# A change to a kernel

A Trainium2 kernel in raw Bass. Each change is traced through the code before it is run; then its result is given, and at the end why.

## The inputs

From the reference program:

~~~python
D_MODEL = 1024
BATCH = 1
SEQ = 256
DEPTH = 2
HEAD_DIM = 64
N_MOBA_HEADS = D_MODEL // (2 * HEAD_DIM)
N_DSA_HEADS = D_MODEL // (2 * HEAD_DIM)
MOBA_WIDTH = N_MOBA_HEADS * HEAD_DIM
DSA_WIDTH = N_DSA_HEADS * HEAD_DIM
MIX_WIDTH = MOBA_WIDTH + DSA_WIDTH
ROPE_THETA = 500000.0
ROPE_DIM = HEAD_DIM // 4
MOBA_BLOCK = 256
MOBA_TOPK = 3
MOBA_Q_CHUNK = 32
N_IDX_HEADS = 8
IDX_DIM = 64
DSA_TOPK = 256
DSA_Q_CHUNK = 64
D_FF = 2816
CONV_WIDTH = 3
NORM_EPS = 1e-6
N_MOD = 6
PROJ_WIDTH = 3 * MOBA_WIDTH + 3 * DSA_WIDTH + N_IDX_HEADS * IDX_DIM + IDX_DIM + N_IDX_HEADS
D_MIX = D_MODEL
S5_WIDTH = D_MIX // 2
S5_GROUP_CH = 16
S5_GROUPS = S5_WIDTH // S5_GROUP_CH
S5_STATE = 64
S5_CHUNK = 128
GLA_WIDTH = D_MIX - S5_WIDTH
GLA_HEADS = 4
GLA_DK = GLA_WIDTH // 2
GLA_HEAD_K = GLA_DK // GLA_HEADS
GLA_HEAD_V = GLA_WIDTH // GLA_HEADS
GLA_GATE_RANK = 16
GLA_GATE_TAU = 16.0
GLA_CHUNK = 64
IN_COLS = S5_WIDTH + 2 * GLA_DK + 2 * GLA_WIDTH + GLA_GATE_RANK
N_EXPERTS = 8
def setup_inputs(seed=0):
    out = dict(first_inputs(seed))
    for name, value in second_inputs(seed + 1).items():
        if name != "x":
            out[name + "_2"] = value
    return out
def setup_inputs(seed=0):
    import zlib
    import numpy as np
    out = dict(_drawn_inputs(seed))
    spreads = {}
    factors = {'g_post_mix': 3.225,
     'g_pre_ffn': 2.961,
     'b_conv': 3.409,
     'g_post_ffn': 4.053,
     'mod_b_2': 3.206,
     's5_lam_re_2': 64.0,
     's5_lam_im_2': 33.832,
     's5_log_dt_2': 35.912,
     's5_b_re_2': 35.408,
     's5_b_im_2': 54.616,
     's5_c_re_2': 43.696,
     's5_c_im_2': 38.544,
     's5_b_glu_2': 64.0,
     'gla_b_alpha_2': 8.0,
     'gla_head_gain_2': 5.808,
     'ln_mix_b_2': 2.721,
     'moe_b_router_2': 5.621,
     'ln_ffn_b_2': 2.839}
    for name, (base, spread) in spreads.items():
        noise = np.random.default_rng([zlib.crc32(name.encode()), seed]).standard_normal(out[name].shape)
        drawn = base * np.exp(spread * noise) if base else spread * noise
        out[name] = jnp.asarray(drawn.astype(out[name].dtype))
    for name, factor in factors.items():
        out[name] = (out[name] * factor).astype(out[name].dtype)
    return out
~~~

## The kernel

This version passes the check below. Parts that the changes do not touch are left out, as marked.

~~~python
import math
import numpy as np
import concourse.bass as bass
from concourse import mybir
F32 = mybir.dt.float32
F32R = mybir.dt.float32r
U8 = mybir.dt.uint8
ALU = mybir.AluOpType
ACT = mybir.ActivationFunctionType
AX = mybir.AxisListType
P = 128
D = 1024
S = 256
NT = S // P
KD = D // P
# ... lines 16 to 23 left out
FF = (2816, 2816, 3584, 3584)
NE = 8
# ... lines 26 to 31 left out
SLOTS = 7
REGION = 20224
SLOT = KD * CW
# ... lines 35 to 50 left out
MW = 2 * CW
GROUPS = FF[3] // MW
CAP = P
OVER = 32
EXTRA = 2 * S // (CAP + 1)
TURNS = NE + EXTRA
assert S <= 2 * CAP
TURN = []
# ... lines 59 to 63 left out
STEP = {what: j for j, what in enumerate(TURN)}
TURNED = {STEP["gate", 1, 1]: 0, STEP["down", GROUPS - 2, 0]: GROUPS - 1} | {STEP["down", g - 1, 1]: g for g in range(1, GROUPS - 1)}
# ... lines 66 to 71 stand in the diff
assert CHUNKS % SLOTS == 0
def by_pool(j):
# ... lines 74 to 116 left out
        self.count, self.at, self.owner = {}, {}, {}
    def of(self, engine):
        return Done(self, engine)
    def until(self, *event):
        return self.sems[event[0]], self.known[event]
    def within(self, r, back, *event):
        name = event[0]
        each = self.known["each", name]
        return self.sems[name], r * each + max(self.known[event] - back * each, 0)
class Done:
    def __init__(self, signals, engine):
        self.signals, self.engine, self.last = signals, engine, None
    def begin(self):
        self.before = dict(self.signals.count)
    def end(self, *names):
        for n in names:
            self.signals.at["each", n] = self.signals.count[n] - self.before.get(n, 0)
# ... lines 134 to 137 left out
        s.at[event] = s.count[name]
# ... lines 139 to 144 left out
        assert event not in s.at, event
        s.count[name] = s.count.get(name, 0) + 16
        s.at[event] = s.count[name]
# ... lines 148 to 155 left out
    kind, l, _, g = key[:4]
    if kind == "down":
        return ("pe_used", "down", l, 0, g)
    return ("pe_tile", "up", l, 0, 2 * g + 1) if key[4] else ("pe_used", "up", l, g)
# ... lines 160 to 211 left out
def program(nc, A, out, sems, known):
    sig = Signals(sems, known)
    until, within = sig.until, sig.within
    sb = lambda name, cols, dt=F32: nc.alloc_sbuf_tensor(name, [P, cols], dt)[:, :]
    parts = {}
    def sb_split(name, cols):
        t = sb(name, cols)
        parts[name] = nc.alloc_sbuf_tensor_at(name + "_part", [P, cols], F32R, offset=nc.sbuf_base - 4 * cols)
        return t
    def split(ap):
        return bass.AP(parts[ap.tensor.name], ap.offset, ap.ap)
    def whole(ap):
        return split(ap).bitcast(F32)
    plan = chunk_plan()
    where = {key: i for i, (key, _) in enumerate(plan)}
    x = sb("x", NT * D).rearrange("p (t d) -> p t d", t=NT)
# ... lines 228 to 234 stand in the diff
    mod_acc = sb("mod_acc", CW)
# ... lines 236 to 242 stand in the diff
    ident = sb("ident_sb", P)
    causal = sb("causal_sb", NT * S).rearrange("p (t s) -> p t s", t=NT)
# ... lines 245 to 248 left out
    before = sb("before_sb", NE * NE).rearrange("p (a b) -> p a b", a=NE)
# ... lines 250 to 262 left out
    moe = sb("moe", 12 * NE * NT).rearrange("p (v t e) -> p v t e", v=12, t=NT)
# ... lines 264 to 266 left out
        def __init__(self, at=0):
# ... lines 268 to 344 left out
    iota = cm("", n=CAP)
    xg = cm("", k=KD, n=CAP)
    xg_hi = cm("", k=KD, n=CAP)
    pick = cm("", t=NT, n=CAP)
# ... lines 349 to 352 left out
    moe_hT_hi = cm("", b=2, n=MW)
    moe_y = cm("", n=D)
    over_pick = cm("", t=NT, n=P)
    over_spread = cm("", n=S)
    over_s = cm("", n=P)
    moe_hi = [cm("", n=SLOT) for _ in range(SLOTS - 1)] + [hT.rearrange("p k s -> p (k s)")]
    place = cm("", t=NT, n=TURNS)
# ... lines 360 to 365 left out
    over_y_lo = moe_s
# ... lines 367 to 372 stand in the diff
    junk = ffn_tmp.rearrange("p b s -> p (b s)")
    level_rows = idx_r.rearrange("p b s -> p (b s)")
    psum = [nc.alloc_psum_tensor(f"bank{i}", [P, 512], F32)[:, :] for i in range(8)]
    bank_of = {}
# ... lines 377 to 429 left out
        _, k, n = source(key)
        return slot(key)[:, 0:k * n].rearrange("p (k n) -> p k n", k=k)
    def hi_part(key):
        _, k, n = source(key)
# ... lines 434 to 440 left out
        _, k, n = source(key)
# ... lines 442 to 454 left out
    with nc.Block() as block:
        @block.tensor
        def _(pe):
# ... lines 458 to 461 left out
            def bank(key, freed, among=None):
                among = among or usable[0]
                b = among[turn[0] % len(among)]
                turn[0] += 1
                if user[b]:
                    pe.wait_ge(*until(*user[b]))
                user[b] = freed
                bank_of[key] = b
                return psum[b]
            def transposes(key, freed, pieces, among=None):
                o = bank(key, freed, among)
                for c, piece in pieces:
                    m = nc.tensor.transpose(o[0:piece.shape[1], c:c + P], piece, ident)
                m.then_inc(*done("pe_tile", *key))
# ... lines 476 to 494 left out
                m.then_inc(*done("pe_tile", "columns", l, part))
# ... lines 496 to 500 left out
                m.then_inc(*done("pe_tile", "gate", l, h))
# ... lines 502 to 521 left out
                            m.then_inc(*done("pe_tile", "norm", l, stage, b))
# ... lines 523 to 539 left out
                        m.then_inc(*done("pe_tile", "norm_t", l, t, b))
# ... lines 541 to 552 left out
                        m.then_inc(*done("pe_tile", *key))
# ... lines 554 to 571 left out
                m.then_inc(*done("pe_tile", *key))
# ... lines 573 to 584 left out
                m.then_inc(*done("pe_tile", *key))
# ... lines 586 to 600 left out
                    m.then_inc(*done("pe_tile", *key))
# ... lines 602 to 623 left out
                            m.then_inc(*done("pe_tile", "idx", l, t, n))
# ... lines 625 to 650 left out
                                    m.then_inc(*done("pe_tile", "sc", l, w))
# ... lines 652 to 681 left out
                        m.then_inc(*done("pe_tile", "pv", l, u - 2))
# ... lines 683 to 736 left out
                        m.then_inc(*done("pe_tile", "y", l, "mix"))
# ... lines 738 to 759 left out
                                last.then_inc(*done("pe_tile", "up", l, 0, 2 * g + i))
# ... lines 761 to 788 left out
                                last.then_inc(*(done("pe_tile", "y", l, "ffn") if t else done("pe_used", "y", l, "ffn")))
# ... lines 790 to 817 left out
                norm_tiles(l, "mix", b_turned)
# ... lines 819 to 831 left out
                    m.then_inc(*done("pe_tile", "lg", l))
# ... lines 833 to 841 left out
                                    m.then_inc(*done("pe_tile", "bu", l, u, r))
# ... lines 843 to 864 left out
                                    m.then_inc(*done("pe_tile", "s5o", l, u))
# ... lines 866 to 905 left out
                    m.then_inc(*done("pe_tile", "glu", l, b))
# ... lines 907 to 916 left out
                        m.then_inc(*done("pe_tile", *key))
# ... lines 918 to 934 left out
                            m.then_inc(*done("pe_tile", "off", l, par))
# ... lines 936 to 948 left out
                                    m.then_inc(*done("pe_tile", "lv", l, n, par))
# ... lines 950 to 961 left out
                    m.then_inc(*done("pe_tile", "go", l, t))
# ... lines 963 to 973 left out
            def route():
# ... lines 975 to 978 left out
                for b in range(4):
                    pe.wait_ge(*until("hTd" if b % 2 else "hT", 3, "ffn", b))
# ... lines 981 to 985 left out
                    if b == 1:
                        for t in range(NT):
                            nc.tensor.matmul(halves[0][0:NE, t * P:(t + 1) * P], router_b[0:1, :], ones[0:1, :],
# ... lines 989 to 994 stand in the diff
                for t in range(NT):
                    m = nc.tensor.matmul(logits[:, t * 4 * NE:(t + 1) * 4 * NE].rearrange("p (g c) -> p g c", g=4),
                                         router_out[:, t * P:(t + 1) * P], pieces, start=True, stop=True)
# ... lines 998 to 1014 stand in the diff
                        last = nc.tensor.matmul(z_b, split(spread[:, t * P:(t + 1) * P]), split(y[:, c * 512:(c + 1) * 512]),
                                                start=y is moe_y, stop=y is moe_y_lo)
                    last.then_inc(*done(*event))
                def over_products(j, n, late=False):
# ... lines 1019 to 1021 left out
                    if not late:
                        pe.wait_ge(*loaded(("moe", 3, "wide", j), n, 1))
# ... lines 1024 to 1036 left out
                    else:
                        at = (what == "up") * P
                        for right in rights:
                            for i in range(KD // 2):
                                k = a * (KD // 2) + i
                                for q in range(4):
                                    last = nc.tensor.matmul(psum[2 + g % 2][OVER * q:OVER * (q + 1), at:at + P], over_x[:, k, :],
                                                            right[:, i, q * P:(q + 1) * P], start=k == 0 and right is rights[0],
                                                            stop=k == KD - 1 and right is rights[-1], skip_group_check=True)
# ... lines 1046 to 1051 stand in the diff
                            nc.tensor.matmul(z_b[:, k * OVER:(k + 1) * OVER], x[:, t, k * P:(k + 1) * P], over_pick[:, t, 0:OVER],
                                             start=t == 0, stop=t == NT - 1)
                    for t in range(NT):
                        m = nc.tensor.transpose(z_b[:, S + t * P:S + (t + 1) * P], over_pick[:, t, :], ident)
                    m.then_inc(*done("pe_tile", "over_picked"))
                def body(e, r):
                    now, before_ = turn_waits(e, r)
# ... lines 1059 to 1064 stand in the diff
                                pe.wait_ge(*now("moe_h", g - (1 if wide else 2)))
                            elif before_:
                                pe.wait_ge(*before_("moe_h", GROUPS - 1 - g))
                        if what == "down" and a == 0:
                            pe.wait_ge(*now("moe_hT_lo", g))
                            if g == 0 and before_:
                                pe.wait_ge(*now("moe_y_lo", 1))
                        pe.wait_ge(*now("moe_lo_pool" if by_pool(j) else "moe_lo", j))
                        wh, w = moe_parts(e, j)
                        if what == "down":
                            for i in range(2):
                                hs = slice((2 * a + i) * P, (2 * a + i + 1) * P)
                                for c in range(2):
                                    cs = slice(c * 512, (c + 1) * 512)
# ... lines 1079 to 1091 left out
                            over_products(j + 2, r).then_inc(*done("pe_tile", "over", j + 2))
                            over_products(j + 3, r).then_inc(*done("pe_tile", "over", j + 3))
# ... lines 1094 to 1096 left out
                            nc.tensor.transpose(psum[2 + f % 2][:, 0:P], over_h, ident).then_inc(*done("pe_tile", "over_turned", f))
# ... lines 1098 to 1105 left out
                        if j + wide in Z_AT and before_:
                            i = Z_AT[j + wide]
                            if i == 0:
                                pe.wait_ge(*until("dve_chain", "over_x"))
                                pe.wait_ge(*until("act_chain", "over_spread"))
                            pe.wait_ge(*(now("moe_added", i - 1) if i else now("moe_y_lo", 1)))
                            spread_y(i, "moe_z", i, e)
                        if j == (0 if wide else SPREAD_AT):
                            if e == "loop":
                                pe.wait_ge(*now("moe_added", 3))
                            for t in range(NT):
                                m = nc.tensor.transpose((turn_b if wide else z_b)[:, t * P:(t + 1) * P], pick[:, t, :], ident)
# ... lines 1118 to 1128 stand in the diff
                    nc.tensor.matmul(o[:, part * NE:(part + 1) * NE], ones, sel[:, 0, :], start=True, stop=False)
                    m = nc.tensor.matmul(o[:, part * NE:(part + 1) * NE], lhs, sel[:, 1, :], start=False, stop=True)
                m.then_inc(*done("pe_tile", "places"))
                pe.wait_ge(*until("placed"))
# ... lines 1133 to 1142 left out
                over_products(CHUNKS - 1, n, True).then_inc(*done("pe_tile", "over_done"))
# ... lines 1144 to 1150 left out
                rows_ = (slice(0, 64), slice(64, P))
# ... lines 1152 to 1162 left out
                             start=True, stop=True).then_inc(*done("pe_tile", "cT"))
# ... lines 1164 to 1172 left out
            norm_tiles(0, "mix")
# ... lines 1174 to 1208 left out
                norm_tiles(l, "ffn")
# ... lines 1210 to 1247 left out
        def _(pool):
# ... lines 1249 to 1253 left out
                nc.gpsimd.tensor_copy(eC[:, :, 0:1], s5p[:, l - 2, 1, :].unsqueeze(2)).then_inc(*done("pool_chain", l, "c0"))
                nc.gpsimd.tensor_copy(eS[:, :, 0:1], s5p[:, l - 2, 2, :].unsqueeze(2)).then_inc(*done("pool_chain", l, "s0"))
# ... lines 1256 to 1263 left out
                nc.gpsimd.tensor_tensor(oc, ca, cb, ALU.mult).then_inc(*done("pool_chain", l, k, h0, 0))
                nc.gpsimd.tensor_tensor(ta, sa, sb_, ALU.mult).then_inc(*done("pool_chain", l, k, h0, 1))
                nc.gpsimd.tensor_tensor(os_, sa, cb, ALU.mult).then_inc(*done("pool_chain", l, k, h0, 2))
                nc.gpsimd.tensor_tensor(tb, ca, sb_, ALU.mult).then_inc(*done("pool_chain", l, k, h0, 3))
                pool.wait_ge(*done.prev())
                nc.gpsimd.tensor_tensor(oc, oc, ta, ALU.subtract).then_inc(*done("pool_chain", l, k, h0, 4))
                nc.gpsimd.tensor_tensor(os_, os_, tb, ALU.add).then_inc(*done("pool_chain", l, k, h0, 5))
# ... lines 1271 to 1290 left out
            def mixture():
                def body(e, r):
                    now, _ = turn_waits(e, r)
# ... lines 1294 to 1297 left out
                                pool.wait_ge(*until("pe_tile", "over", j))
# ... lines 1299 to 1308 left out
            def rotate(l, u):
# ... lines 1310 to 1316 left out
                    pool.wait_ge(*until("pe_tile", "s5o", l, u - 4))
                nc.gpsimd.tensor_tensor(h[0], c, g[:, 0], ALU.mult).then_inc(*done("pool_chain", l, "r", u, 0))
                nc.gpsimd.tensor_tensor(p5[:, 0], s, g[:, 1], ALU.mult).then_inc(*done("pool_chain", l, "r", u, 1))
                nc.gpsimd.tensor_tensor(h[1], s, g[:, 0], ALU.mult).then_inc(*done("pool_chain", l, "r", u, 2))
                nc.gpsimd.tensor_tensor(p5[:, 1], c, g[:, 1], ALU.mult).then_inc(*done("pool_chain", l, "r", u, 3))
                pool.wait_ge(*done.prev())
                nc.gpsimd.tensor_tensor(h[0], h[0], p5[:, 0], ALU.subtract).then_inc(*done("pool_chain", l, "r", u, 4))
# ... lines 1324 to 1328 left out
            def variance(l, stage):
                power(stat[:, 58:59], l, "post", stage, 0)
# ... lines 1331 to 1343 stand in the diff
                    power(stat[:, 42 + t:43 + t], l, "post", stage, t)
# ... lines 1345 to 1348 left out
            for l in range(LAYERS):
# ... lines 1350 to 1367 left out
                elif l == 2:
# ... lines 1369 to 1376 stand in the diff
        def _(act):
            done = sig_act
            def tile(*key):
                act.wait_ge(*until("pe_tile", *key))
                return psum[bank_of[key]]
            def run(out_, in_, func, *event, **kw):
                return nc.scalar.activation(out_, in_, func, **kw).then_inc(*done(*event))
            def load(dst, src, *event):
                return act.dma_start(dst, src).then_inc(*done.dma(*event))
# ... lines 1386 to 1392 left out
            def norm_out(l, stage):
                act.wait_ge(*until("scales", l, stage))
                scale, shift = modulation(l, stage)
                for b in (0, 2):
                    p_ = tile("norm", l, stage, b)
                    for i in range(2):
                        k = 2 * b + i
                        name = ("hT", l, stage, b) if i else ("hT_half", l, stage, b)
                        run(hT[:, k, :], p_[:, i * S:(i + 1) * S], ACT.Identity, *name,
                            scale=scale[:, k:k + 1], bias=shift[:, k:k + 1])
            def norm_half(l, t):
                act.wait_ge(*until("scales", l, "mix"))
                scale, shift = modulation(l, "mix")
                for b in (0, 2):
                    act.wait_ge(*until("pe_tile", "norm_t", l, t, b))
                    p_ = psum[bank_of["norm", l, "mix", b]]
                    for i in range(2):
                        k = 2 * b + i
                        name = ("hT", l, "t", t, b) if i else ("hT_half", l, "mix", t, b)
                        run(hT[:, k, t * P:(t + 1) * P], p_[:, i * S + t * P:i * S + t * P + P], ACT.Identity, *name,
                            scale=scale[:, k:k + 1], bias=shift[:, k:k + 1])
            def norm_split(l):
                act.wait_ge(*until("scales", l, "ffn"))
                scale, shift = modulation(l, "ffn")
# ... lines 1417 to 1454 left out
                    act.wait_ge(*until("pe_tile", "in", l, PROJ_ORDER[i - len(in_hi)]))
# ... lines 1456 to 1463 left out
            def mixer_one(l):
# ... lines 1465 to 1512 left out
                for u, (g, t, n) in enumerate(UNITS1):
# ... lines 1514 to 1521 left out
                        act.wait_ge(*until("pe_tile", "pT", l, u - 2))
                    kn = (t + 1) * P
                    heads = unit_heads(t, n)
                    for i, h in enumerate(heads):
                        event = ("att_exp", l, u) if i == len(heads) - 1 else ("act_chain", l, "exp", u, i)
                        run(att_p[:, u % 2, i * kn:(i + 1) * kn], att_s[:, u % 2, i * kn:(i + 1) * kn], ACT.Exp, *event,
                            bias=att_nm[:, u, i:i + 1], accum_out=att_rs[:, g, t, h:h + 1])
# ... lines 1529 to 1538 left out
            def mixer_two(l):
# ... lines 1540 to 1570 left out
                                *(("gla_blocks", l, n, par) if last else ("act_chain", l, "block", n, par, r)))
                for n in (6, 7):
# ... lines 1573 to 1579 stand in the diff
                    run(gD[:, m % 2, :], gD[:, m % 2, :], ACT.Exp, "gla_e", l, half, scale=1.0 / 16)
                    if m == 1:
# ... lines 1582 to 1607 left out
            def load_rows(l, stage):
                if (l, stage) != (0, "mix"):
                    before_ = (l, "mix") if stage == "ffn" else (l - 1, "ffn")
                    act.wait_ge(*(until("x_gained", *before_, 1) if before_[0] >= 2 else until("x_new", *before_)))
                if l < 2:
# ... lines 1613 to 1619 stand in the diff
                    act.wait_ge(*(until("normed", l - 1, "mix", 1) if l > 2 else until("x_new", l - 1, "mix")))
                load(mod_gate[:, 0, :], b[2 * D:3 * D].partition_broadcast(P), f"gate_bias_mix{l}")
                load(mod_gate[:, 1 + l % 2, :], b[5 * D:6 * D].partition_broadcast(P), f"gate_bias_ffn{l}")
            def mixture():
                def leading_part(e, r, j):
                    key = ("moe", 3, e, j)
                    now, before_ = turn_waits(e, r)
                    act.wait_ge(*loaded(key, r, int(e == "wide")))
                    if j >= SLOTS:
                        act.wait_ge(*now("moe_used", j - SLOTS))
                    elif before_:
                        act.wait_ge(*before_("moe_used", j - SLOTS + CHUNKS))
                    hi, w = moe_parts(e, j)
                    run(split(hi), w, ACT.Copy, "moe_hi", j, e)
# ... lines 1634 to 1645 stand in the diff
                def over_silu(g):
                    if g:
                        act.wait_ge(*until("pe_tile", "over", STEP["up", g, 1]))
                        act.wait_ge(*until("dve_chain", "over_h", g - 1))
                    run(over_s, psum[2 + g % 2][:, 0:P], ACT.Silu, "act_chain", "over_silu", g)
                def body(e, r):
                    now, before_ = turn_waits(e, r)
# ... lines 1653 to 1655 left out
                    for j in range(CHUNKS):
# ... lines 1657 to 1661 left out
                        if j in silu:
                            g = silu[j]
                            act.wait_ge(*now("moe_used", STEP["gate", g, 1]))
                            if g:
                                act.wait_ge(*now("moe_h", g - 1))
                            elif before_:
                                act.wait_ge(*before_("moe_h", GROUPS - 1))
# ... lines 1669 to 1671 left out
                        if j == (3 if wide else SPREAD_AT + 3):
                            act.wait_ge(*now("moe_spread_t"))
# ... lines 1674 to 1682 stand in the diff
                            run(split(moe_hT_hi[:, g % 2, :]), psum[4], ACT.Copy, "moe_hT_hi", g, e)
                        if wide and j - 3 in OVER_H:
                            g = OVER_H[j - 3]
                            act.wait_ge(*until("pe_tile", "over_turned", g))
                            run(over_hT[:, g % 2, :], psum[2 + g % 2][:, 0:P], ACT.Copy, "act_chain", "over_hT", g)
                act.wait_ge(*until("pe_tile", "router", 1))
# ... lines 1689 to 1702 stand in the diff
                    run(split(moe_y[:, c * 512:(c + 1) * 512]), y_gated[:, c * 512:(c + 1) * 512], ACT.Copy, "moe_y_last", c)
                act.wait_ge(*until("post", 3, "ffn", "over_y", 1))
# ... lines 1705 to 1730 left out
            def ffn(l):
                groups = ffn_groups(l)
                for g in range(groups):
# ... lines 1734 to 1738 left out
                    for f in (2 * g, 2 * g + 1):
                        p_ = tile("up", l, 0, f)
                        if l < 2:
                            if g:
                                act.wait_ge(*until("up_act", l, 0, f - 2))
                            run(ffn_tmp[:, f % 2, :], p_[:, 0:S], ACT.Identity, "tap", l, f,
                                scale=col(l, "w_conv", 1, 44 + f), bias=col(l, "b_conv", 1, f))
# ... lines 1746 to 1799 left out
            for l in range(LAYERS):
# ... lines 1801 to 1812 left out
                if l < 2:
                    squares(l, "ffn", (1,))
# ... lines 1815 to 1820 stand in the diff
                    load(iota, A["const_iota"], "const_moe", 1)
# ... lines 1822 to 1827 stand in the diff
                    continue
# ... lines 1829 to 1838 left out
        def _(dve):
            done = sig_dve
            v = nc.vector
            def tile(*key):
                dve.wait_ge(*until("pe_tile", *key))
                return psum[bank_of[key]]
# ... lines 1845 to 1857 left out
            def columns_out(l, part, q0, q1):
                p_ = tile("columns", l, part)[:, 0:2 * ADA].rearrange("p (i q) -> p q i", i=2)
                bias = col(l, "b_ada" if l < 2 else "mod_b_2", 2 * (q1 - q0), 2 * q0).rearrange("p (q i) -> p q i", i=2)
                dst = mod_col[:, l % 2, 2 * q0:2 * q1].rearrange("p (q i) -> p q i", i=2)
                v.tensor_tensor(dst, p_[:, q0:q1, :], bias, ALU.add).then_inc(*done("mod_col", l, part))
            def pick_gate(l, h):
                if h >= 2:
                    dve.wait_ge(*until("pe_tile", "gate", l, h - 2))
# ... lines 1866 to 1873 left out
                v.tensor_tensor(dst, p_, dst, ALU.add).then_inc(*done("mod_gate", l, h))
# ... lines 1875 to 1905 left out
                v.tensor_scalar(xn[:, t, :], x[:, t, :], stat[:, 32 + t:33 + t], None, ALU.mult).then_inc(*done("xn", l, stage, t))
# ... lines 1907 to 2152 left out
            def last_norm(n):
# ... lines 2154 to 2169 left out
                for t, (mu, var, rs) in enumerate(columns):
                    v.scalar_tensor_tensor(xn[:, t, :], x[:, t, :], stat[:, mu:mu + 1], rows[:, 0, :], ALU.subtract, ALU.mult).then_inc(*link())
                    dve.wait_ge(*until("rstd", 3, "post", "ffn", t))
                    after()
                    for c in range(2):
                        sl = slice(c * 512, (c + 1) * 512)
                        v.scalar_tensor_tensor(x[:, t, sl], xn[:, t, sl], stat[:, rs:rs + 1], rows[:, 1, sl], ALU.mult, ALU.add)\
# ... lines 2177 to 2184 stand in the diff
                hot, mine, wide, room, ids = moe[:, 10], moe[:, 11], moe[:, 1, 0, :], moe[:, 1, 1, :], moe[:, 2, 0, :]
                v.scalar_tensor_tensor(rank_of, pl, 1.0, sel, ALU.add, ALU.mult).then_inc(*link())
                v.tensor_copy(total, p_[:, 2 * NE:3 * NE]).then_inc(*link())
                after()
                v.tensor_scalar(rank_of, rank_of, -1.0, None, ALU.add).then_inc(*done("placed"))
                after()
                v.tensor_copy(place[:, :, 0], rank_of[:, :, 0]).then_inc(*link())
# ... lines 2192 to 2265 left out
                def turn_experts():
# ... lines 2267 to 2275 left out
                    v.tensor_tensor(ids, ids, iota[:, 0:NE], ALU.add).then_inc(*link())
                    v.tensor_copy(turns[:, NE - 1:TURNS], stat[:, 52:52 + n]).then_inc(*link())
                    after()
                    v.tensor_copy(turns[:, 1:NE - 1], ids[:, 1:NE - 1]).then_inc(*link())
                    after()
# ... lines 2281 to 2287 stand in the diff
                    v.scalar_tensor_tensor(z, o, weight[:, t, at], z, ALU.mult, ALU.add).then_inc(*done(*event))
                def y_low(now, e):
                    for c in range(2):
                        cs = slice(c * 512, (c + 1) * 512)
                        dve.wait_ge(*now("moe_y", c))
                        v.tensor_tensor(split(moe_y_lo[:, cs]), psum[6 + c], whole(moe_y[:, cs]), ALU.subtract).then_inc(*done("moe_y_lo", c, e))
# ... lines 2294 to 2307 stand in the diff
                    shift = mod_col[:, 1, 24:24 + KD].unsqueeze(2).broadcast_to([P, KD, OVER])
                    v.tensor_tensor(over_x, p_, scale, ALU.mult).then_inc(*link())
                    after()
                    v.tensor_tensor(over_x, over_x, shift, ALU.add).then_inc(*done("dve_chain", "over_x"))
                def over_product(g):
                    dve.wait_ge(*until("pe_tile", "over", STEP["up", g, 1]))
                    dve.wait_ge(*until("act_chain", "over_silu", g))
# ... lines 2315 to 2317 left out
                def body(e, r):
                    now, before_ = turn_waits(e, r)
# ... lines 2320 to 2322 left out
                    for j in range(CHUNKS):
# ... lines 2324 to 2347 left out
                        if e == "first":
# ... lines 2349 to 2354 left out
                            if j == 21:
                                turn_experts()
# ... lines 2357 to 2362 stand in the diff
                            dve.wait_ge(*now("moe_spread_t"))
# ... lines 2364 to 2367 left out
                def residual(i):
# ... lines 2369 to 2373 left out
                    v.tensor_tensor(xn[:, t, sl], xn[:, t, sl], gate[:, sl], ALU.mult).then_inc(*link())
                    after()
# ... lines 2376 to 2388 stand in the diff
                    body("loop", r)
                done.end("moe_lo", "moe_added", "moe_h", "moe_hT_lo", "moe_pick_one", "moe_y_lo", "moe_xg_lo")
                body("wide", n)
                dve.wait_ge(*within(n, 1, "moe_used", CHUNKS - 1, "wide"))
                halves = [slice(c * 512, (c + 1) * 512) for c in range(2)]
                for c, cs in enumerate(halves):
                    v.tensor_tensor(y_gated[:, cs], psum[6 + c], gate[:, cs], ALU.mult).then_inc(*done("post", 3, "ffn", "y", c))
# ... lines 2396 to 2819 left out
~~~

## The check

Each version is built for the chip and then run in the instruction-level simulator with its race detector on. The run must end, and the outputs must be finite and agree with the reference within bounds. A version can fail by a data race, a semaphore race, a deadlock, NaN or inf, wrong values, a read of memory that it has not written, or a refusal by the build. The simulator fills memory that was never written with NaN and refuses most reads of bytes that still belong to an earlier tile.

## Change 1, to the kernel above

~~~diff
--- before.py
+++ after.py
@@ -66,6 +66,7 @@
 PICKED = STEP["up", GROUPS - 1, 1]
 Z_AT = {3 + i: i for i in range(4)}
 SPREAD_AT = 7
+OVER_AT = STEP["up", GROUPS - 2, 1]
 RESIDUAL_AT = {STEP["down", 1 + i, 1]: i for i in range(4)}
 OVER_H = {STEP["up", g, 0] + 2: g for g in range(GROUPS)}
 assert CHUNKS % SLOTS == 0
@@ -228,7 +229,7 @@
     xn = sb_split("xn", NT * D).rearrange("p (t d) -> p t d", t=NT)
     hT = sb_split("hT", KD * S).rearrange("p (k s) -> p k s", k=KD)
     ring = sb_split("ring", SLOTS * SLOT)
-    mod_gate = sb("mod_gate", 3 * D).rearrange("p (m d) -> p m d", m=3)
+    mod_gate = sb_split("mod_gate", 3 * D).rearrange("p (m d) -> p m d", m=3)
     mod_col = sb("mod_col", 2 * 48).rearrange("p (b c) -> p b c", b=2)
     fused = sb("fused", 2 * KD).rearrange("p (b c) -> p b c", b=2)
     scale_col = sb("scale_col", 2 * KD).rearrange("p (b c) -> p b c", b=2)
@@ -236,7 +237,7 @@
     gate_pick = sb("gate_pick", 4 * P).rearrange("p (b c) -> p b c", b=4)
     ada_rows = sb("ada_rows_sb", ADA)
     c_wide = sb("c_wide", KD * (AT + 32)).rearrange("p (k c) -> p k c", k=KD)
-    rows = sb("rows", 2 * D).rearrange("p (m d) -> p m d", m=2)
+    rows = sb_split("rows", 2 * D).rearrange("p (m d) -> p m d", m=2)
     ffn_rows = sb_split("ffn_rows", 8 * S)
     hf = ffn_rows[:, 0:4 * S].rearrange("p (b s) -> p b s", b=4)
     ffn_tmp = ffn_rows[:, 4 * S:8 * S].rearrange("p (b s) -> p b s", b=4)
@@ -367,6 +368,8 @@
     over_x = ffn_rows[:, 1024:1280].rearrange("p (k n) -> p k n", k=KD)
     over_hT = ffn_rows[:, 1280:1536].rearrange("p (b n) -> p b n", b=2)
     over_iota = gate_pick[:, 0, :]
+    xm_hi, xm_lo = mod_gate[:, 0:NT, :], rows
+    last_rows = ffn_rows.rearrange("p (m d) -> p m d", m=2)
     y_gated = xg.rearrange("p k n -> p (k n)")
     over_gated = xg_hi.rearrange("p k n -> p (k n)")[:, 0:512]
     turns = nc.alloc_sbuf_tensor("turns", [P, TURNS], mybir.dt.int32)[:, :]
@@ -989,6 +992,10 @@
                                              start=False, stop=False, skip_group_check=True)
                     if b >= 2:
                         m.then_inc(*done("pe_tile", "router", b - 2))
+                for i in range(4):
+                    c, t = i // 2, i % 2
+                    transposes(("xm", i), ("hTd", 3, "moe", i), [(q * P, hT[:, 4 * c + q, t * P:(t + 1) * P]) for q in range(4)],
+                               ((0, 1, 2, 4)[i],))
                 pe.wait_ge(*until("router_out", 1))
                 pe.wait_ge(*until("logits", 1))
                 pieces = ident.rearrange("p (g c) -> p g c", g=4)[:, :, 0:NE]
@@ -998,17 +1005,27 @@
                 m.then_inc(*done("pe_tile", "logits"))
             def mixture():
                 up_b, pick_b, y_b, turn_b, z_b = psum[0:4], psum[2:4], psum[6:8], psum[4], psum[5]
+                def gather(o, part, b, *event):
+                    for i in range(4):
+                        k = 4 * b + i
+                        for t in range(NT):
+                            m = nc.tensor.matmul(o[:, i * CAP:(i + 1) * CAP], split(part[:, t, k * P:(k + 1) * P]), split(pick[:, t, :]),
+                                                 start=t == 0, stop=t == NT - 1)
+                    m.then_inc(*done("moe_picked", *event))
                 def pick_tiles(e, r):
                     if e == "start":
-                        pe.wait_ge(*until("x_gained", 3, "mix", 1))
+                        pe.wait_ge(*until("hT", 3, "moe", 3))
+                    elif e == "first":
+                        pe.wait_ge(*until("dve_chain", "over_x"))
+                        pe.wait_ge(*until("act_chain", "over_spread"))
                     pe.wait_ge(*(until("moe_pick_one", 1, e) if r is None else within(r, 0, "moe_pick_one", 1, e)))
                     for b in range(2):
-                        for i in range(4):
-                            k = 4 * b + i
-                            for t in range(NT):
-                                m = nc.tensor.matmul(pick_b[b][:, i * CAP:(i + 1) * CAP], x[:, t, k * P:(k + 1) * P], pick[:, t, :],
-                                                     start=t == 0, stop=t == NT - 1)
-                        m.then_inc(*done("moe_picked", b, e))
+                        gather((y_b if e == "start" else pick_b)[b], xm_hi, b, b, e)
+                    if e == "start":
+                        pe.wait_ge(*until("hTd", 3, "moe", 3))
+                    gather(z_b, xm_lo, 0, 2, e)
+                    if e == "start":
+                        gather(turn_b, xm_lo, 1, 3, e)
                 def spread_y(i, *event):
                     t, c = i // 2, i % 2
                     for y in (moe_y, moe_y_lo):
@@ -1046,6 +1063,7 @@
                     return last
                 def over_picked():
                     pe.wait_ge(*until("dve_chain", "over_pick"))
+                    pe.wait_ge(*until("x_gained", 3, "mix", 1))
                     pe.wait_ge(*until("moe_spread", "first"))
                     for k in range(KD):
                         for t in range(NT):
@@ -1059,6 +1077,7 @@
                     wide = e == "wide"
                     for j, (what, g, a) in enumerate(TURN):
                         if j < 2:
+                            pe.wait_ge(*(before_("moe_xg_hi", j) if before_ else until("moe_xg_hi", j, "start")))
                             pe.wait_ge(*(before_("moe_xg_lo", j) if before_ else until("moe_xg_lo", j, "start")))
                         if what == "gate" and a == 0:
                             if g >= (1 if wide else 2):
@@ -1118,11 +1137,14 @@
                             m.then_inc(*done("moe_spread_t", e))
                         if j == PICKED and not wide:
                             pick_tiles(e, r)
-                            if e == "first":
-                                over_picked()
+                        if j == PICKED + 1 and not wide:
+                            pe.wait_ge(*now("moe_xg_hi", 0))
+                            gather(pick_b[0], xm_lo, 1, 3, e)
+                        if j == OVER_AT and e == "first":
+                            over_picked()
                 pe.wait_ge(*until("chosen"))
                 pe.wait_ge(*until("const_moe", 1))
-                o = bank(("places",), ("placed",))
+                o = bank(("places",), ("placed",), (3,))
                 sel = moe[:, 8]
                 nc.tensor.matmul(o[:, 0:NE], earlier, sel[:, 0, :], start=True, stop=True)
                 for part, lhs in ((1, earlier), (2, ones)):
@@ -1331,13 +1353,14 @@
                 power(stat[:, 14:15], l, "post", stage, 1)
             def gains(l, stage):
                 nl, nstage = (l, "ffn") if stage == "mix" else (l + 1, "mix")
+                gb_ = last_rows if (l, stage) == (3, "mix") else rows
                 pool.wait_ge(*until(f"rows_{stage}{l}", 1))
                 pool.wait_ge(*(until("hT_lo", l, 3) if (l, stage) == (2, "mix") else until("normed", l, stage, 1)))
                 for t in range(NT):
                     pool.wait_ge(*(until("pe_tile", "norm", nl, nstage, 3) if t else until("norm_turned", nl, nstage)))
-                    nc.gpsimd.tensor_tensor(x[:, t, :], x[:, t, :], rows[:, 0, :], ALU.mult).then_inc(*done("pool_chain", l, stage, "gain", t))
+                    nc.gpsimd.tensor_tensor(x[:, t, :], x[:, t, :], gb_[:, 0, :], ALU.mult).then_inc(*done("pool_chain", l, stage, "gain", t))
                     pool.wait_ge(*done.prev())
-                    nc.gpsimd.tensor_tensor(x[:, t, :], x[:, t, :], rows[:, 1, :], ALU.add).then_inc(*done("x_gained", l, stage, t))
+                    nc.gpsimd.tensor_tensor(x[:, t, :], x[:, t, :], gb_[:, 1, :], ALU.add).then_inc(*done("x_gained", l, stage, t))
             def powers(l, stage):
                 nl, nstage = (l, "ffn") if stage == "mix" else (l + 1, "mix")
                 for t in range(NT):
@@ -1369,8 +1392,10 @@
                     variance(l, "ffn")
                     gains(l, "ffn")
                 else:
+                    pool.wait_ge(*until("normed", l, "mix", 1))
+                    nc.gpsimd.memset(xn, 0.0).then_inc(*done("x_gained", l, "mix", 2))
+                    pool.wait_ge(*until("moe_used", 1, "first"))
                     gains(l, "mix")
-                    nc.gpsimd.memset(xn, 0.0).then_inc(*done("x_gained", l, "mix", 2))
                     mixture()
                     variance(l, "ffn")
         @block.scalar
@@ -1573,7 +1598,8 @@
                     token_out(n)
                 gelu(0)
                 token_out(4)
-                load_rows(l, "mix")
+                if l == 2:
+                    load_rows(l, "mix")
                 act.wait_ge(*until("gla_zero", l))
                 for m, half in enumerate([P] + LEVELS[:-1]):
                     act.wait_ge(*until("gla_d", l, half))
@@ -1613,7 +1639,7 @@
                     load(rows[:, 0, :], A["g_post_" + stage][l].partition_broadcast(P), f"rows_{stage}{l}", 0)
                 else:
                     for i, g in enumerate("gb"):
-                        load(rows[:, i, :], A[f"ln_{stage}_{g}_2"][l - 2].partition_broadcast(P), f"rows_{stage}{l}", i)
+                        load((last_rows if (l, stage) == (3, "mix") else rows)[:, i, :], A[f"ln_{stage}_{g}_2"][l - 2].partition_broadcast(P), f"rows_{stage}{l}", i)
             def load_gate_bias(l):
                 b = A["b_ada"][l] if l < 2 else A["mod_b_2"][l - 2]
                 if l:
@@ -1634,12 +1660,7 @@
                 def picked(e, r):
                     for b in range(2):
                         act.wait_ge(*(until("moe_picked", b, e) if r is None else within(r, 0, "moe_picked", b, e)))
-                        for i in range(4):
-                            k = 4 * b + i
-                            run(xg[:, k, :], psum[2 + b][:, i * CAP:(i + 1) * CAP], ACT.Identity, "moe_xg", k, e,
-                                scale=scale_col[:, 1, k:k + 1], bias=mod_col[:, 1, 24 + k:25 + k])
-                        act.wait_ge(*(until("moe_xg", 4 * b + 3, e) if r is None else within(r, 0, "moe_xg", 4 * b + 3, e)))
-                        run(split(xg_hi[:, 4 * b:4 * b + 4, :]), xg[:, 4 * b:4 * b + 4, :], ACT.Copy, "moe_xg_hi", b, e)
+                        run(split(xg_hi[:, 4 * b:4 * b + 4, :]), psum[(6 if e == "start" else 2) + b].rearrange("p (k n) -> p k n", k=4), ACT.Copy, "moe_xg_hi", b, e)
                 def y_out(*name):
                     for c in range(2):
                         run(split(moe_y[:, c * 512:(c + 1) * 512]), psum[6 + c], ACT.Copy, *name[:1], c, *name[1:])
@@ -1674,9 +1695,9 @@
                             run(split(last_spread if wide else spread), psum[4 if wide else 5][:, 0:S], ACT.Copy, "moe_spread", e)
                         if j == CHUNKS - 1 and not wide:
                             picked(e, r)
-                            if e == "first":
-                                act.wait_ge(*until("pe_tile", "over_picked"))
-                                run(split(over_spread), psum[5][:, S:2 * S], ACT.Copy, "act_chain", "over_spread")
+                        if j == OVER_AT + 3 and e == "first":
+                            act.wait_ge(*until("pe_tile", "over_picked"))
+                            run(split(over_spread), psum[5][:, S:2 * S], ACT.Copy, "act_chain", "over_spread")
                         if j in turned:
                             g = turned[j]
                             act.wait_ge(*now("moe_turned", g))
@@ -1689,14 +1710,14 @@
                 for j in range(3):
                     leading_part("first", None, j)
                 picked("start", None)
-                load_rows(3, "ffn")
                 body("first", None)
                 act.wait_ge(*until("turns"))
                 n = act.value_load(turns[0:1, 0:1], min_val=NE - 2, max_val=TURNS - 2)
                 done.begin()
                 with act.Fori(0, n) as r:
                     body("loop", r)
-                done.end("moe_hi", "moe_xg", "moe_xg_hi", "moe_y", "moe_silu", "moe_spread", "moe_hT_hi")
+                done.end("moe_hi", "moe_xg_hi", "moe_y", "moe_silu", "moe_spread", "moe_hT_hi")
+                load_rows(3, "ffn")
                 body("wide", n)
                 for c in range(2):
                     act.wait_ge(*until("post", 3, "ffn", "y", c))
@@ -1815,6 +1836,7 @@
                 if l < 3:
                     norm_split(l)
                 else:
+                    load_rows(l, "mix")
                     norm_out(l, "ffn")
                 if l == 3:
                     load(earlier, A["const_earlier"], "const_moe", 0)
@@ -1822,6 +1844,10 @@
                     p_ = tile("router", 0)
                     for g in range(2):
                         run(router_out[32 * g:32 * g + NE, :], p_[32 * g:32 * g + NE, 0:S], ACT.Copy, "router_out", g)
+                    for i in range(4):
+                        c, t = i // 2, i % 2
+                        p_ = tile("xm", i)
+                        run(split(xm_hi[:, t, c * 512:(c + 1) * 512]), p_, ACT.Copy, "hT", 3, "moe", i)
                     act.wait_ge(*until("moe_shift"))
                     run(moe[:, 7], moe[:, 6], ACT.Exp, "moe_exp")
                     mixture()
@@ -2177,8 +2203,16 @@
                             .then_inc(*done("post", 3, "ffn", "out", 2 * t + c))
             def mixture():
                 sel, cb = moe[:, 8], moe[:, 9]
+                def x_low(i):
+                    c, t = i // 2, i % 2
+                    cs = slice(c * 512, (c + 1) * 512)
+                    dve.wait_ge(*until("hT", 3, "moe", i))
+                    v.tensor_tensor(split(xm_lo[:, t, cs]), psum[bank_of["xm", i]], whole(xm_hi[:, t, cs]), ALU.subtract)\
+                        .then_inc(*done("hTd", 3, "moe", i))
                 v.memset(place, 0.0).then_inc(*link())
                 v.memset(weight, 0.0).then_inc(*link())
+                for i in range(2):
+                    x_low(i)
                 p_ = tile("places")
                 pl = p_[:, 0:NT * NE].rearrange("p (t e) -> p t e", t=NT)
                 rank_of, total, over, rank = moe[:, 6], moe[:, 0, 0, :], moe[:, 4, 0, :], moe[:, 5, 0, :]
@@ -2281,7 +2315,7 @@
                     v.tensor_scalar(turns[:, 0:1], rank[:, NE - 1:NE], NE - 2.0, None, ALU.add).then_inc(*done("turns"))
                 def picks(e, at):
                     for t in range(NT):
-                        v.tensor_scalar(pick[:, t, :], iota, place[:, t, at], None, ALU.is_equal).then_inc(*done("moe_pick_one", t, e))
+                        v.tensor_scalar(split(pick[:, t, :]), iota, place[:, t, at], None, ALU.is_equal).then_inc(*done("moe_pick_one", t, e))
                 def add_z(i, at, o, *event):
                     t, c = i // 2, i % 2
                     z = xn[:, t, c * 512:(c + 1) * 512]
@@ -2294,14 +2328,15 @@
                 def x_part(e, r):
                     for b in range(2):
                         ks = slice(4 * b, 4 * b + 4)
-                        dve.wait_ge(*(until("moe_xg_hi", b, e) if r is None else within(r, 0, "moe_xg_hi", b, e)))
-                        v.tensor_tensor(split(xg[:, ks, :]), xg[:, ks, :], whole(xg_hi[:, ks, :]), ALU.subtract).then_inc(*done("moe_xg_lo", b, e))
+                        dve.wait_ge(*(until("moe_picked", 2 + b, e) if r is None else within(r, 0, "moe_picked", 2 + b, e)))
+                        p_ = psum[5] if b == 0 else psum[4 if e == "start" else 2]
+                        v.tensor_copy(split(xg[:, ks, :]), p_.rearrange("p (k n) -> p k n", k=4)).then_inc(*done("moe_xg_lo", b, e))
                 def low_part(j, e, now):
                     dve.wait_ge(*now("moe_hi", j))
                     hi, w = moe_parts(e, j)
                     v.tensor_tensor(split(w), w, whole(hi), ALU.subtract).then_inc(*done("moe_lo", j, e))
                 def over_x_parts():
-                    dve.wait_ge(*until("pe_tile", "over_picked"))
+                    dve.wait_ge(*until("act_chain", "over_spread"))
                     after()
                     p_ = psum[5][:, 0:S].rearrange("p (k n) -> p k n", k=KD)
                     scale = scale_col[:, 1, :].unsqueeze(2).broadcast_to([P, KD, OVER])
@@ -2357,6 +2392,8 @@
                             if j == 27:
                                 last_columns()
                                 after()
+                            if j == OVER_AT + 3:
+                                over_x_parts()
                         if wide_ and j in RESIDUAL_AT:
                             residual(RESIDUAL_AT[j])
                         if j == CHUNKS // 2 and not wide_:
@@ -2376,13 +2413,15 @@
                     v.scalar_tensor_tensor(x[:, t, sl], x[:, t, sl], ALPHA, xn[:, t, sl], ALU.mult, ALU.add).then_inc(*done("post", 3, "ffn", "residual", i))
                 assert EXTRA == 3
                 picks("start", slice(0, 1))
+                for i in (2, 3):
+                    x_low(i)
                 for j in range(3):
                     low_part(j, "first", lambda *ev: until(*ev, "first"))
-                x_part("start", None)
+                    if j == 0:
+                        x_part("start", None)
                 wide_expert()
                 dve.wait_ge(*until("x_gained", 3, "mix", 2))
                 body("first", None)
-                over_x_parts()
                 n = dve.value_load(turns[0:1, 0:1], min_val=NE - 2, max_val=TURNS - 2)
                 done.begin()
                 with dve.Fori(0, n) as r:
~~~

### Trace

1. Inventory, in diff order.
 - `OVER_AT` is added. `mod_gate` and `rows` become `sb_split`.
 - `xm_hi` aliases `mod_gate[:, 0:2]`, `xm_lo` aliases `rows`, and `last_rows` aliases `ffn_rows`.
 - PE `route` gains four `transposes` calls on `hT`, into banks 0, 1, 2, 4.
 - PE `gather` replaces the fp32 pick matmuls. The start uses banks 6, 7, 5, 4; later turns use 2, 3, 5 and then 2 again. `moe_picked` gains indices 2 and 3.
 - `over_picked` moves to `OVER_AT` with an `x_gained` wait. At `j < 2`, PE also waits for `moe_xg_hi`. `places` is pinned to bank 3.
 - Pool: `gains` reads `last_rows` for (3, mix), the `xn` memset moves ahead of it, and a `moe_used 1 first` wait is added.
 - ACT: `load_rows(3,"mix")` moves to just before `norm_out`. `picked` becomes one copy per bank, `over_spread` moves to `OVER_AT + 3`, and `xm_hi` copies are added. `load_rows(3,"ffn")` moves from before `body("first")` to after the loop.
 - DVE: `x_low`, split `picks`, an `x_part` that copies from PSUM, and a moved `over_x_parts`.

2. Sizes. `moe_hT_hi` rows are filled from the whole 512-column `psum[4]`, so MW = 512, CW = 256 and SLOT = 2048. GROUPS = 3584/512 = 7. With two gate, two up and two down steps per group, CHUNKS = 42, a multiple of 7 as asserted. The order lines are left out, but `TURNED` fits gate, up, then the previous group's down. That gives `PICKED` ("up", 6, 1) = 37, down 5 at 38 and 39, down 6 at 40 and 41, and `OVER_AT` = 31.

3. Are the new operands legal? `split` looks up `parts[ap.tensor.name]`, and both retyped tensors now have an entry. The aliases add no space. Each gather piece is 128 columns and four fill one 512-column bank. Each DVE instruction here reads one tensor from PSUM at most, and Pool touches only SBUF. Legal.

4. Are the route banks safe? ACT's `xm_hi` copy waits for `tile("xm", i)`. DVE's `x_low(i)` waits for `until("hT", 3, "moe", i)` before it reads the same bank, so the two readers are ordered. The start gather writes bank 4 only after `until("hTd", 3, "moe", 3)`. The first gate step passes `moe_xg_hi` and `moe_xg_lo`, whose producers follow these reads. Bank 5's reader is covered by the `moe_xg_lo` wait at `j < 2`.

5. Does the start deadlock? PE issues all four `transposes` calls before its router_out wait, and ACT makes the copies with no DVE wait between. DVE does `x_low(0)`, `x_low(1)`, then `places`, then `picks`, then `x_low(2)`, `x_low(3)`. PE's pick wait needs `moe_pick_one`, which precedes `x_low(2)` on DVE, and bank 5 is gathered only after `hTd ... 3`. The cycle does not form.

6. Does Pool's `until("moe_used", 1, "first")` block itself? DVE makes chunks 0 to 2 by `low_part(j, "first", ...)`, so PE can finish chunks 0 and 1 without Pool. DVE waits only for `x_gained ... 2`, which is now the earlier memset. Progress holds.

7. Bank 5 in the first turn. `over_picked` at 31 waits for `moe_spread`. ACT copies the upper half and DVE waits for `over_spread` before reading the lower half. PE's pick at 37 waits for `over_x` and `over_spread`. Closed for the first turn.
 In a loop turn, `moe_spread` on ACT precedes the `moe_hi` copies whose low parts PE awaits at 37, because ACT is FIFO.

8. `over_x` lies in `ffn_rows` columns 1024 to 1279, inside `last_rows`. `over_picked` waits for `x_gained 3 mix 1`, so the gain rows are dead before DVE writes `over_x`. Other tenants of `ffn_rows` at that time are partly in left-out lines and cannot be judged.

9. Bank 2 is reused for index 3. PE waits `now("moe_xg_hi", 0)` before `gather(pick_b[0], xm_lo, 1, 3, e)`. DVE reads it after `moe_picked 3`, and the next turn's `j = 1` waits for `moe_xg_lo 1`. Ordered.

10. `rows` is now live far longer. Who overwrites it? ACT calls `load_rows(3, "ffn")` after the loop, which starts DMAs into `rows[:, 0, :]` and `rows[:, 1, :]`, the bytes of `xm_lo`. Its printed wait is only `until("x_gained", *before_, 1)` with `before_ = (3, "mix")`, met during the first turn.

11. Is ACT already past the last PE read of `xm_lo`? In the last loop trip PE gathers index 2 at j = 37 and index 3 at j = 38, the latter after `moe_xg_hi 0`.
 ACT produces `moe_xg_hi 0` in `picked` at j = 41. It then waits for `moe_picked 1`, which PE signals before index 2 and index 3 are issued, and copies the second half.

12. Could a later ACT wait close it? After `picked`, the printed body has only, for first, the wait for `over_picked`, then `now("moe_turned", g)` and, for wide, the over copy. `moe_turned 6` belongs to PE's j = 38, in lines before `Z_AT`; everything from there to the end of PE's body is printed, and the gather comes after it. So that signal precedes the index 3 gather.
 `leading_part` at 41 waits for `moe_used 34`. The `silu` waits concern gate steps and the `moe_h` of the group before, all before 37 of that trip.

13. Could `y_out` wait for `moe_used 41` of that trip? Its call line is left out. PE's first down step and `Z_AT` both wait for `now("moe_y_lo", 1)` under `before_`, so a turn's y is evacuated inside the following turn. For the last loop trip that is `body("wide")`, after `load_rows`. The `Fori` loops are per engine and no barrier is printed.

14. So the index 3 gather, 8 matmuls reading `xm_lo[:, t, 512:1024]`, is unordered with the DMA into those bytes. `moe_picked 2` and `3` are awaited by DVE alone. The old code read x here, and `rows` had no reader left to protect.

15. Remaining places. `memset(xn)` now waits only for `normed`; the later waits on norm transposes guard x in `gains`. `load_rows(3, "mix")` writes `ffn_rows` behind a wait on the previous layer only; its neighbours there are left out, so that stays a secondary risk of the same kind.

16. Weighing: the index 3 gather has no edge to the row load in any schedule, so a race detector should object even if the DMA's latency often hides the damage. No earlier certain fault was found. The forecast is a data race on `rows`, the DMA write from `load_rows(3, "ffn")` against PE reads of `xm_lo` in the last loop turn.

Verdict before the run: it fails with a data race (chance of passing: 21 in 100).

### Result

The version failed with a data race.

~~~text
RaceCondition: Single-core race (core 0)
WRITE(rows) without proper synchronization with prior op READ(rows_part_53) which is PE instruction #11868, but this WRITE is only synchronized with PE instructions through #11867. The current op is SDMA packets on HWDGE queue of Activation (qActDynamicHW) engines 0,1,2,3,4,5,6,7,8,9,10,11,12,13,14,15 (#84 on engine 0).
Prior Instruction I-10415 :  PE Matmult wait:S[moe_xg_hi]>=R[PE_tmp_10412] out=[dt.float32@bank2_set:[[512, 128], [1, 128]]] in=[dt.float32r@region_part_56_set+2312:[[20224, 128], [1, 128]], dt.float32r@rows_part_53_set+512:[[2048, 128], [1, 128]]] start_tensor_calc=True stop_tensor_calc=False tile_size=(128, 128) tile_position=(0, 0) 
Current Instruction I-15610 : ACT DMACopy wait:S[x_gained]>=7 out=[dt.float32@rows_set:[[2048, 128], [1, 1024]]] in=[dt.float32@in_ln_ffn_g_2_set+1024:[[0, 128], [1, 1024]]] queue=qActDynamicHW mode=Copy oob_is_err=True cce_op=AluOpType.bypass single_packet=False ant_dge_precooked=True  update:S[rows_ffn3]+=16
~~~

## Trying a fix

Step 14 found it: PE #11868 reads `rows_part_53`+512 for `moe_picked` 3, and ACT's DMA #84, waiting only for `x_gained`>=7, writes `rows`. Nothing supplies PE's last loop completion. Bank 2 is likely exposed similarly if left-out wide over products precede `moe_xg_lo` 1.

~~~diff
--- before.py
+++ after.py
@@ -1079,4 +1079,6 @@
                         if j < 2:
                             pe.wait_ge(*(before_("moe_xg_hi", j) if before_ else until("moe_xg_hi", j, "start")))
+                            if wide and j == 0:
+                                pe.wait_ge(*before_("moe_xg_lo", 1))
                             pe.wait_ge(*(before_("moe_xg_lo", j) if before_ else until("moe_xg_lo", j, "start")))
                         if what == "gate" and a == 0:
@@ -1718,4 +1720,5 @@
                     body("loop", r)
                 done.end("moe_hi", "moe_xg_hi", "moe_y", "moe_silu", "moe_spread", "moe_hT_hi")
+                act.wait_ge(*within(n, 1, "moe_picked", 3, "loop"))
                 load_rows(3, "ffn")
                 body("wide", n)
~~~

`within(n, 1, ...)` adds n - 1 trips to the count recorded for the traced one, so it names the last trip's index 3 gather; in-order matmuls cover index 2 too. That gather needs nothing ACT does later. DVE makes `moe_xg_lo` 1 right after 0, from gathers already issued, so the PE wait cannot block. The remaining risk is a fault in the wide turn or the last norm that the early stop hid. Chance of passing: 80 in 100.

The patched version passed the check.

The pass confirms that the reported pair is ordered; the patched version was not run on a chip. ACT's new wait cures the race, giving up the row load's overlap with the last gather. The wait on `moe_xg_lo` 1 guessed at left-out lines and was not tested alone. Whether it is needed is not shown: the wait at j = 1 in step 9 covers only writes issued after it, and the call of the over product for gate 0, which writes `psum[2]`, is in left-out lines.

## Why change 1 failed

A load that overwrites a buffer must be ordered after the last read by every engine. A wait that was met in the first turn says nothing of PE's later trips. Before the change the pick matmuls read `x`, and the Pool reads of `rows` were covered by `x_gained`.

The rule comes from the message and the code's waits. One wait on the last matmul's signal is enough, because the Trainium skill's TensorE page says matmuls complete in program order.

On a chip nothing orders the pair either, and gain values could replace `xm_lo`; DMA latency may hide it (not run).

The trace in hindsight. The forecast was right. Steps 10 to 14 decided it and hold. Recounts agree: 42 chunks, `PICKED` 37, `OVER_AT` 31, 8 matmuls in the index 3 gather. Step 2 inferred the chunk order from `TURNED`; steps 8, 9, 12, 13 and 15 rested partly on left-out lines, and step 6 on which chunks `by_pool` assigns. In step 12, `moe_used` 34 is the wait for chunk 41. If the body makes chunks three steps ahead, as the three calls before it suggest, the wait at step 41 is for `moe_used` 37, which also precedes the index 3 gather. The run got past the starts doubted in steps 5 and 6 without deadlock. The secondary risk in step 15, `load_rows(3, "mix")` into `ffn_rows`, stands unchanged in the patched version, so the simulator does not object to it.

To carry over. When a change gives a buffer a new, later reader through an alias, recheck every load into that buffer: one that replaces the data being read must be ordered after the new reader's last read of it, including the last trip of a loop on another engine.
